# A change to a kernel

A Trainium2 kernel in raw Bass. Each change is traced through the code before it is run; then its result is given, and at the end why.

## The inputs

From the reference program:

~~~python
D_MODEL = 1024
BATCH = 1
SEQ = 512
DEPTH = 2
DEC_BATCH = 8
DEC_SEQ = 1
PAST_LEN = 2048
PAGE_SIZE = 128
EPS = 1e-6
N_SUB = 3
MACARON_W = 0.5
D_FF = 2816
HG_HEADS = 8
HG_KEY = 128
HG_VAL = 128
HG_WIDTH = HG_HEADS * HG_VAL
HG_CHUNK = 64
SSM_HEADS = 16
SSM_HEAD_DIM = 64
SSM_INNER = SSM_HEADS * SSM_HEAD_DIM
SSM_GROUPS = 4
SSM_STATE = 128
SSM_CONV = 4
SSM_CONV_CH = SSM_INNER + 2 * SSM_GROUPS * SSM_STATE
SSM_CHUNK = 64
AB_SIZES = (HG_HEADS * HG_KEY, HG_HEADS * HG_KEY, HG_WIDTH, HG_WIDTH, SSM_INNER, SSM_CONV_CH, SSM_HEADS)
AB_IN = sum(AB_SIZES)
AB_OUT = HG_WIDTH + SSM_INNER
MLA_HEADS = 16
MLA_Q_RANK = 512
MLA_KV_RANK = 256
MLA_NOPE = 128
MLA_ROPE = 64
MLA_V = 128
MLA_SCALE = (MLA_NOPE + MLA_ROPE) ** -0.5
ROPE_THETA = 10000.0
Q_BLOCK = 128
kernel_name = "hgrn2_ssd_mla_macaron_adaln_step"
F32 = jnp.float32
~~~

The reference program's inputs, by name, type and shape:

~~~text
x_prompt: float32 [1, 512, 1024]
x_sample: float32 [8, 1, 1024]
c_prompt: float32 [1, 1024]
c_sample: float32 [8, 1024]
state_hgrn: float32 [8, 8, 128, 128]
state_ssm: float32 [8, 16, 128, 64]
state_conv: float32 [8, 3, 2048]
cache_ckv: float32 [160, 128, 256]
cache_kpe: float32 [160, 128, 64]
page_table: int32 [8, 16]
ada_w: float32 [2, 1024, 9216]
ada_b: float32 [2, 9216]
norm_pre: float32 [2, 3, 1024]
norm_post: float32 [2, 3, 1024]
ffn_wg: float32 [2, 2, 1024, 2816]
ffn_wu: float32 [2, 2, 1024, 2816]
ffn_wd: float32 [2, 2, 2816, 1024]
w_in_ab: float32 [1024, 7184]
w_out_ab: float32 [2048, 1024]
hg_lb_logits: float32 [3, 1024]
hg_norm: float32 [1024]
ssm_conv_w: float32 [4, 2048]
ssm_conv_b: float32 [2048]
ssm_dt_bias: float32 [16]
ssm_a_log: float32 [16]
ssm_d: float32 [16]
ssm_norm: float32 [1024]
mla_w_dq: float32 [1024, 512]
mla_g_q: float32 [512]
mla_w_uq: float32 [512, 3072]
mla_w_dkv: float32 [1024, 320]
mla_g_kv: float32 [256]
mla_w_uk: float32 [256, 16, 128]
mla_w_uv: float32 [256, 16, 128]
mla_w_o: float32 [2048, 1024]
~~~

## The kernel

This version passes the check below. Parts that the changes do not touch are left out, as marked.

~~~python
from contextlib import ExitStack
import numpy as np
# ... lines 3 to 8 stand in the diff
AX_X = mybir.AxisListType.X
P = 128
D = 1024
DC = D // P
NP_ = 512
NB = 8
T = NP_ + NB
HT = T // 2
FC = 2816 // P
NSEQ = 1 + NB
# ... lines 19 to 21 left out
NCH = NP_ // CH
LEVELS = (64, 32, 16, 8, 4, 2, 1)
HG = 8
# ... lines 25 to 28 left out
RC = 2
ROPE = 64
# ... lines 31 to 33 left out
QR_ = 32
QUARTERS = P // QR_
PAGE_W = 4 * PAGE + 64
# ... lines 37 to 54 stand in the diff
    put("reset", np.tile((np.arange(NP_) % CH != 0), (P, 1)))
    sel = np.zeros((NB, NB, P))
    sel[np.arange(NB), np.arange(NB)] = 1
    put("sel", sel)
    sel16 = np.zeros((16, 16, P))
    sel16[np.arange(16), np.arange(16)] = 1
    put("sel16", sel16)
    put("causal", (r[:, None] <= r[None, :]).astype(np.float32))
    put("neg", np.where(r[None, :] <= r[:, None], 0.0, NEG))
    half = ROPE // 2
    inv = (10000.0 ** (-np.arange(half, dtype=np.float32) / half)).astype(np.float32)
    pos = np.concatenate([np.arange(NP_), np.full(NB, PAST)]).astype(np.float32)
    ang = (inv[:, None] * pos[None]).astype(np.float32)
    put("cos", np.tile(np.cos(ang), (4, 1)))
    put("sin", np.concatenate([-np.sin(ang), np.sin(ang)] * 2))
    perm = np.zeros((P, P))
    perm[(r // ROPE) * ROPE + (r + half) % ROPE, r] = 1
    put("perm", perm)
    put("fold", (r[:, None] % QR_ == r[None, :] % QR_).astype(np.float32))
    own = np.full((QR_, NB, NB), NEG)
    own[:, np.arange(NB), np.arange(NB)] = 0
    put("own", own)
    masks = np.zeros((P, len(LEVELS), P), np.int32)
# ... lines 78 to 84 stand in the diff
    LOADS["mod"] = 0
    n = NMOD // 3
    for layer in range(2):
        for sub in range(3):
            s = layer * 3 + sub
            if sub != 1:
                LOADS["up", s] = n
# ... lines 92 to 104 left out
            LOADS["down", s] = n
# ... lines 106 to 108 left out
def build_program(nc, A, O):
    ctx = ExitStack()
# ... lines 111 to 124 stand in the diff
        GM = sb("post_scale", [P, DC, NSEQ])
        CS = sb("silu_c", [P, DC, QR_])
        W = sb("weight_ring", [P, 2, WS * P])
        AD = sb("ada_chunks", [P, 3 * DC * P])
# ... lines 129 to 138 stand in the diff
                self.t, self.at = t, start
            def take(self, *shape, rows=P):
                n = int(np.prod(shape))
                ap = self.t[0:rows, self.at:self.at + n]
                self.at += n
                assert self.at <= self.t.shape[1], self.at
                if len(shape) == 1:
                    return ap
# ... lines 147 to 155 stand in the diff
        ar = Arena(BIG)
        OC = ar.take(16, T)
# ... lines 158 to 171 left out
        VS = ar.take(P, rows=NB)
        AT = ar.take(NCH, P)
# ... lines 174 to 180 stand in the diff
        ar = Arena(BIG, mix0)
        CW = ar.take(SG_, 4, 5)
# ... lines 183 to 209 left out
        EA = ar.take(GH, NB)
        SS = ar.take(NCH, GH, HD)
# ... lines 212 to 218 stand in the diff
        SUU = CV[:, 0:2, :]
        ar = Arena(BIG, mix0)
# ... lines 221 to 223 left out
        KPE = ar.take(T)
# ... lines 225 to 231 left out
        QR = ar.take(T)
        QP = ar.take(T)
        QN = ar.take(2, T)
# ... lines 235 to 239 left out
        SNB = ar.take(2, 4)
        SRS = ar.take(2, 4)
        SRI = ar.take(2, 4)
        ar = Arena(BIG, mla0)
# ... lines 244 to 246 left out
        PTO = ar.take(QR_, rows=NB)
        DST = ar.take(8)
        ROW = ar.take(QR_ + P, rows=1)
# ... lines 250 to 257 stand in the diff
        TABLE = sb("page_table", [1, NB * NPAGE], I32)
        stage_done = sem("stage_done")
        const_in = sem("const_in")
        wait_passed = sem("wait_passed")
        w_arrived = [sem("w_arrived0"), sem("w_arrived1")]
        w_free = sem("w_free")
        ada_arrived = sem("ada_arrived")
        mod_ready = sem("mod_ready")
        mod_sums = sem("mod_sums")
        mod_copied = sem("mod_copied")
        pre_sq = sem("pre_sq")
        sums_ready = sem("sums_ready")
        var_ready = sem("var_ready")
# ... lines 271 to 277 stand in the diff
        y_taken = sem("y_taken")
        out_stored = sem("out_stored")
        c_exp = sem("c_exp")
        N_FENCES = 32
        vec_in = sem("vec_in")
# ... lines 283 to 359 left out
        m_cks = sem("m_cks")
# ... lines 361 to 395 left out
        def fencer(eng):
            state = [0]
            def fence():
                state[0] += 1
                eng.drain().then_inc(stage_done, 1)
                eng.wait_ge(stage_done, 3 * state[0])
            return fence
        def pair(bank, cols=HT, rows=P):
            return PS[0:rows, bank:bank + 2, 0:cols]
        def two(ap):
            return ap.rearrange("p (a b) -> p a b", a=2)
        def apart(eng):
            eng.sem_inc(wait_passed, 1)
        def w_ready(pe, base, i, jj):
# ... lines 410 to 419 stand in the diff
            sp.dma_start(NPRE[:, :, :], A["norm_pre"]).then_inc(const_in, 16)
            sp.dma_start(NPOST[:, :, :], A["norm_post"]).then_inc(const_in, 16)
            sp.dma_start(TABLE[:, :], A["page_table"]).then_inc(const_in, 16)
            def load(base, i, jj, tiles, src):
                slot = (base + jj) % 2
                sp.wait_ge(w_free, i * 2 + (base + jj + 1))
                sp.dma_start(W[:, slot, 0:tiles * P], src).then_inc(w_arrived[slot], 16)
            def ffn_up(s, f):
                base = LOADS["up", s]
                with sp.Fori(0, FC // 2) as i:
                    for jj in range(2):
                        load(base, i, jj, 2 * DC, A["ffn_gu"][i * 2 + (f * FC + jj)])
            def down(s, src, tiles, first):
                base = LOADS["down", s]
                with sp.Fori(0, DC // 2) as i:
                    for jj in range(2):
                        load(base, i, jj, tiles, src[i * 2 + (first + jj)])
                        if s < 5:
                            sp.wait_ge(mod_sums, i * 2 + ((s + 1) * 8 + jj + 1))
                            sp.dma_start(AD[:, :], A["ada_w"][i * 2 + ((s + 1) * 8 + jj)]).then_inc(ada_arrived, 16)
# ... lines 440 to 442 left out
            for layer in range(2):
# ... lines 444 to 453 left out
                else:
                    base = LOADS["latent"]
# ... lines 456 to 461 left out
                    with sp.Fori(0, NB // 2) as b:
                        for bb in range(2):
                            sp.wait_ge(k_free[bb], b + 1)
                            for pg in range(NPAGE):
                                page = sp.value_load(TABLE[0:1, bass.ds(b * (2 * NPAGE) + (bb * NPAGE + pg), 1)],
                                                     min_val=0, max_val=A["pages"].shape[0] - 1)
                                sp.dma_start(PAGES[bb][pg], A["pages"][page]).then_inc(k_in[bb], 16)
# ... lines 469 to 471 left out
                ffn_up(layer * 3 + 2, layer * 2 + 1)
                down(layer * 3 + 2, A["ffn_wd"], FC, (layer * 2 + 1) * DC)
        @block.gpsimd
        def _(pool):
            pool.sem_inc(s_stored, 1)
            pool.sem_inc(st_ok, 1)
# ... lines 478 to 483 stand in the diff
                pool.dma_start(S0, A["state_hgrn"][h]).then_inc(s_loaded, 16)
                pool.wait_ge(h_s, h + 1)
# ... lines 486 to 491 left out
                pool.sem_inc(s_stored, 1)
            pool.wait_ge(stage_done, 3 * 8)
            for dst, name in ((CW, "conv_w"), (DSK, "ssm_d"), (SNW, "ssm_norm"), (DTW, "w_dt"), (SMS[:, 0:2], "ssm_small")):
                pool.dma_start(dst, A[name]).then_inc(g_in, 16)
            with pool.Fori(0, SG_) as g:
                pool.wait_ge(g_done, g + 1)
                apart(pool)
                pool.dma_start(STC, A["state_conv"][g]).then_inc(st_in, 16)
                pool.dma_start(SM0, A["state_ssm"][g]).then_inc(st_in, 16)
# ... lines 501 to 512 left out
                pool.wait_ge(st_out, g * 80 + 80)
                pool.sem_inc(st_ok, 1)
# ... lines 515 to 520 stand in the diff
            pool.wait_ge(out_stored, 32 * HG + 32)
            pool.wait_ge(stage_done, 3 * N_FENCES)
            pool.dma_start(O["y"], X[:, :, :]).then_inc(out_stored, 16)
            pool.wait_ge(out_stored, 32 * HG + 48)
        @block.tensor
        def _(pe):
            fence = fencer(pe)
            pe.sem_inc(w_free, 2)
            def product(bank, weights, moving, rows=P):
                n = len(weights)
                for k in range(n):
                    for hf in range(2):
                        last = pe.matmul(PS[0:rows, bank + hf, 0:HT], weights[k], moving[k][:, hf * HT:(hf + 1) * HT],
                                         start=(k == 0), stop=(k == n - 1))
# ... lines 535 to 540 stand in the diff
                for k in range(DC):
                    q = k % QUARTERS
                    last = pe.matmul(PS[q * QR_:(q + 1) * QR_, 4, 0:3 * P], CS[:, k, :],
                                     weights[:, k * 3 * P:(k + 1) * 3 * P], start=(k < 4), stop=(k >= 4))
                last.then_inc(mod_sums, 1)
            def mod_fold(s, i, jj):
                pe.wait_ge(mod_copied, i * 2 + (s * 8 + jj + 1))
                for c in range(3):
                    last = pe.matmul(PS[:, 5, c * NSEQ:(c + 1) * NSEQ], MS[:, c * P:(c + 1) * P],
                                     const("fold")[:, 0:NSEQ], start=True, stop=True)
                last.then_inc(mod_ready, 1)
            def modulation():
                with pe.Fori(0, NMOD // 6) as i:
                    for jj in range(2):
                        slot = w_ready(pe, LOADS["mod"], i, jj)
                        mod_sums_of(W[:, slot, :])
                        mod_fold(0, i, jj)
                fence()
            def pre_norm(s):
                pe.wait_ge(pre_sq, DC * (s + 1))
                product(0, [ONES] * DC, rows_of(Y, DC)).then_inc(sums_ready, 1)
                fence()
# ... lines 563 to 577 stand in the diff
                with pe.Fori(0, DC // 2) as i:
                    for jj in range(2):
                        slot = w_ready(pe, base, i, jj)
                        if s < 5:
                            pe.wait_ge(ada_arrived, i * 32 + (16 * (8 * s + jj + 1)))
                            mod_sums_of(AD)
                        pe.wait_ge(y_taken, i * 2 + (s * DC + jj + 1))
                        product(2 * jj, tiles(slot, 0, nk), rows_of(src, nk)).then_inc(y_ready, 1)
                        if s < 5:
                            mod_fold(s + 1, i, jj)
                fence()
            def hgrn():
                fence()
                with pe.Fori(0, HG) as h:
                    pe.wait_ge(h_done, h + 1)
                    slot = w_ready(pe, LOADS["hgrn"], h, 0)
                    product(0, tiles(slot, 0, DC), rows_of(H, DC)).then_inc(h_proj, 1)
                    product(2, tiles(slot, DC, DC), rows_of(H, DC)).then_inc(h_proj, 1)
                    slot = w_ready(pe, LOADS["hgrn"], h, 1)
                    product(4, tiles(slot, DC, DC), rows_of(H, DC)).then_inc(h_proj, 1)
# ... lines 598 to 646 left out
            def ssm():
# ... lines 648 to 656 left out
                with pe.Fori(0, SG_) as g:
                    pe.wait_ge(g_done, g + 1)
                    slot = w_ready(pe, LOADS["ssm"], g, 0)
                    for c in range(3):
                        product(2 * c, tiles(slot, c * DC, DC), rows_of(H, DC)).then_inc(g_proj, 1)
                    slot = w_ready(pe, LOADS["ssm"], g, 1)
# ... lines 663 to 718 left out
                    product(0, [ONES] * 2, rows_of(SUU, 2)).then_inc(g_ss, 1)
                fence()
            def mla():
                base = LOADS["latent"]
                for c in range(4):
                    if c % 2 == 0:
                        slot = w_ready(pe, base, 0, c // 2)
                    product(2 * c, tiles(slot, (c % 2) * DC, DC), rows_of(H, DC)).then_inc(m_proj, 1)
                slot = w_ready(pe, base, 0, 2)
                for c in range(3):
                    pe.wait_ge(m_copy, c + 2)
                    product(2 * (c + 1), tiles(slot, c * DC, DC), rows_of(H, DC)).then_inc(m_proj, 1)
                product(0, [ONES] * 4, rows_of(Y[:, 4:8, :], 4)).then_inc(m_ss, 1)
# ... lines 732 to 737 stand in the diff
                    last = pe.transpose(PS[0:NB, 4, r * P:(r + 1) * P], CKV[:, r, NP_:T], IDENT)
                last.then_inc(m_perm, 1)
                fence()
                def head_pair(i, jj):
                    n = i * 2 + jj
                    slot = w_ready(pe, LOADS["pairs"], i, jj)
                    pe.wait_ge(p_oc, n * 2 + 2)
                    for c in range(3):
                        product(2 * c, tiles(slot, 4 * ((c + 2) % 3), 4), rows_of(CQ, 4)).then_inc(p_q, 1)
                    pe.wait_ge(p_qc, n * 3 + 3)
                    product(0, [const("perm")], [QR]).then_inc(p_perm, 1)
# ... lines 749 to 791 left out
                def decode(b2, bb):
# ... lines 793 to 795 left out
                    for j in range(4):
                        for part in range(4):
                            for q in range(QUARTERS):
# ... lines 799 to 803 left out
                                else:
                                    half = part - RC
                                    pe.matmul(out[:, half * 64:half * 64 + 64], QPB[:, half, :],
                                              page[:, 4 * PAGE:4 * PAGE + 64], start=False, stop=(half == 1))
                    own = PS[0:QR_, 1, 0:NB]
# ... lines 809 to 821 left out
                    pe.matmul(PS[:, 7, 0:1], const("fold"), DST[:, 6:7], start=True, stop=True).then_inc(b_tot, 1)
# ... lines 823 to 839 left out
                for bb in range(2):
                    pe.sem_inc(k_free[bb], 1)
# ... lines 842 to 845 left out
                slot = w_ready(pe, LOADS["uv"], 0, 0)
# ... lines 847 to 852 left out
                pe.sem_inc(w_free, 1)
                slot = w_ready(pe, LOADS["uv"], 0, 1)
                for hh in range(8):
                    for k in range(RC):
                        last = pe.matmul(PS[:, 1, hh * NB:(hh + 1) * NB], W[:, slot, (k * 8 + hh) * P:(k * 8 + hh + 1) * P],
                                         OL[:, k, 8 + hh, :], start=(k == 0), stop=(k == RC - 1))
                last.then_inc(u_o, 1)
# ... lines 860 to 866 stand in the diff
                pre_norm(s)
                if s == 1:
                    hgrn()
                    ssm()
                    down(s, OC, 16)
                elif s == 4:
# ... lines 873 to 880 stand in the diff
            fence = fencer(act)
            def root(q):
                act.wait_ge(var_ready, q)
                act.activation(R[:, :], R[:, :], ACT.Sqrt).then_inc(root_ready, 1)
            def pre_norm(s):
# ... lines 886 to 905 stand in the diff
                    for jj in range(2):
                        act.wait_ge(y_ready, i * 2 + (s * DC + jj + 1))
                        act.sem_inc(w_free, 1)
                        act.activation(two(Y[:, i * 2 + jj, :]), pair(2 * jj), ACT.Copy)
                        act.activation(two(H[:, i * 2 + jj, :]), pair(2 * jj), ACT.Square).then_inc(y_taken, 1)
                fence()
            def hgrn():
# ... lines 913 to 915 left out
                with act.Fori(0, HG) as h:
                    for n, dst in enumerate((E1, E2, E3)):
                        act.wait_ge(h_proj, h * 4 + (n + 1))
                        if n == 1:
                            act.sem_inc(w_free, 1)
                        act.activation(two(dst), pair(2 * n), ACT.Exp, scale=-1.0).then_inc(h_exp, 1)
                    act.wait_ge(h_proj, h * 4 + 4)
                    act.sem_inc(w_free, 1)
                    act.activation(VV.rearrange("p a b -> p (a b)"), PS[:, 6, :], ACT.Copy)
                    act.activation(VS, PS[0:NB, 7, 0:P], ACT.Copy).then_inc(h_v, 1)
# ... lines 926 to 935 left out
                    act.activation(KDT.rearrange("p a b -> p (a b)"), PS[:, 4, :], ACT.Copy).then_inc(h_kdt, 1)
                    act.wait_ge(h_o, h * 2 + 2)
                    act.activation(SQO[:, 0:NP_], PS[:, 6, :], ACT.Square)
                    act.activation(SQO[:, NP_:T], PS[:, 7, 0:NB], ACT.Square).then_inc(h_sq, 1)
# ... lines 940 to 942 left out
                    act.activation(R[:, :], R[:, :], ACT.Exp, scale=-0.5).then_inc(h_r, 1)
                fence()
            def ssm():
# ... lines 946 to 956 left out
                with act.Fori(0, SG_) as g:
# ... lines 958 to 964 left out
                    act.activation(EV.rearrange("p a b -> p (a b)"), CV.rearrange("p a b -> p (a b)"), ACT.Exp,
                                   scale=-1.0).then_inc(g_cexp, 1)
# ... lines 967 to 994 left out
            def mla():
# ... lines 996 to 1014 left out
                with act.Fori(0, MH // 4) as i:
                    for jj in range(2):
                        n = i * 2 + jj
                        for c in range(3):
                            act.wait_ge(p_q, n * 3 + (c + 1))
                            dst = QR if c == 0 else QN[:, c - 1, :]
                            act.activation(two(dst), pair(2 * c), ACT.Copy).then_inc(p_qc, 1)
                        act.wait_ge(p_v, n + 1)
                        act.activation(VT.rearrange("p a b c -> p (a b c)").rearrange("p (a b) -> p a b", a=2),
                                       PS[:, 6:8, :], ACT.Copy).then_inc(p_vc, 1)
                        act.wait_ge(p_k, n + 1)
                        act.sem_inc(w_free, 1)
                        act.activation(KN, PS[:, 4:6, :], ACT.Copy).then_inc(p_kc, 1)
                        for hh in range(2):
                            for qb in range(4):
                                nk = (qb + 1) * P
                                act.wait_ge(p_mx, n * 8 + (hh * 4 + qb + 1))
                                act.activation(PR[:, hh, qb, 0:nk], PS[:, 4 * hh + qb, 0:nk], ACT.Exp,
                                               bias=SNB[:, hh, qb:qb + 1], scale=SCALE,
                                               accum_out=SRS[:, hh, qb:qb + 1]).then_inc(p_pr, 1)
                        for hh in range(2):
# ... lines 1036 to 1043 left out
                            act.activation(OC[:, n * 2 + hh, 0:NP_], PS[:, 4 * hh, :], ACT.Copy).then_inc(p_oc, 1)
                fence()
                with act.Fori(0, NB // 2) as b2:
                    for bb in range(2):
                        b = b2 * 2 + bb
                        act.wait_ge(b_mx, b + 1)
                        act.activation(PD.rearrange("p a b -> p (a b)"), PS[:, 0, :], ACT.Exp, bias=DST[:, 3:4],
                                       scale=SCALE, accum_out=DST[:, 4:5])
# ... lines 1052 to 1056 left out
                        act.activation(PTO, PS[0:NB, 5, 0:QR_], ACT.Copy).then_inc(b_ptc, 1)
                        act.wait_ge(b_o, b + 1)
                        act.sem_inc(k_free[bb], 1)
                fence()
                act.wait_ge(u_o, 2)
                for n in range(2):
# ... lines 1063 to 1069 stand in the diff
            for s in range(6):
                pre_norm(s)
                if s == 1:
                    hgrn()
                    ssm()
# ... lines 1075 to 1082 stand in the diff
            fence = fencer(dve)
            tt, ts, stt = dve.tensor_tensor, dve.tensor_scalar, dve.scalar_tensor_tensor
# ... lines 1085 to 1090 stand in the diff
            def bcast(ap, axis, n):
                ap = ap.unsqueeze(axis)
# ... lines 1093 to 1110 stand in the diff
                dve.wait_ge(root_ready, q)
                dve.reciprocal(R[:, :], R[:, :])
                dve.drain()
            def pre_norm(s):
                ts(AM[:, :, :], MOD[:, DC:2 * DC, :], 1.0, None, ALU.add)
                ts(GM[:, :, :], MOD[:, 2 * DC:3 * DC, :], 1.0 if s % 3 == 1 else 0.5, None, ALU.mult)
# ... lines 1117 to 1129 stand in the diff
                tt(Y[:, :, NP_:T], Y[:, :, NP_:T], GM[:, :, 1:NSEQ], ALU.mult)
                for c in range(DC):
                    stt(Y[:, c, 0:NP_], Y[:, c, 0:NP_], GM[:, c, 0:1], R[:, 0:NP_], ALU.mult, ALU.mult)
                dve.drain()
                tt(Y[:, :, NP_:T], Y[:, :, NP_:T], bcast(R[:, NP_:T], 1, DC), ALU.mult)
                for c in range(DC):
                    tt(X[:, c, 0:NP_], X[:, c, 0:NP_], Y[:, c, 0:NP_], ALU.add)
# ... lines 1137 to 1148 stand in the diff
                dve.drain()
# ... lines 1150 to 1156 stand in the diff
                dve.drain()
                tt(LB, LB, bcast(LMX, 1, 3), ALU.subtract).then_inc(lb_exp, 1)
                dve.wait_ge(lb_exp, 2)
                tt(LMX, LB[:, 0, :], LB[:, 1, :], ALU.add)
                dve.drain()
                tt(LMX, LMX, LB[:, 2, :], ALU.add)
# ... lines 1163 to 1169 left out
                with dve.Fori(0, HG) as h:
# ... lines 1171 to 1180 left out
                    ts(FG, E2R, HP[:, 1:2], HP[:, 0:1], ALU.mult, ALU.add).then_inc(h_f, 1)
# ... lines 1182 to 1188 left out
                    dve.tensor_tensor_scan(BB, const("reset"), EB, 0.0, ALU.mult, ALU.add)
                    dve.drain().then_inc(h_d, 1)
                    B4 = BB.rearrange("p (a b) -> p a b", b=CH)
                    tt(KD.rearrange("p (a b) -> p a b", b=CH), B4[:, :, CH - 1:CH].to_broadcast([P, NCH, CH]), B4,
                       ALU.subtract).then_inc(h_d, 1)
                    for n, m in enumerate(LEVELS):
# ... lines 1195 to 1198 left out
                        tt(d[:, :, 0, :], ref, b[:, :, 0, :], ALU.subtract).then_inc(h_d, 1)
# ... lines 1200 to 1218 left out
                    ident = bcast(IDENT, 1, NCH)
                    for n in range(1 + len(LEVELS)):
                        dve.wait_ge(h_p, h * 8 + (n + 1))
                        src = PS[:, n % 4, :].rearrange("p (a b) -> p a b", a=NCH)
# ... lines 1223 to 1248 left out
            def ssm():
# ... lines 1250 to 1265 left out
                dve.tensor_tensor_scan(LA[:, 0:NP_], const("reset", 16), DTV[:, 0:NP_], 0.0, ALU.mult, ALU.add)
# ... lines 1267 to 1270 left out
                with dve.Fori(0, SG_) as g:
# ... lines 1272 to 1277 left out
                    dve.tensor_copy(SELG.rearrange("p a b -> p (a b)"), const("sel16", 16)[:, bass.ds(g * (GH * P), GH * P)])
# ... lines 1279 to 1356 left out
                    ts(two(R[:, :]), pair(0), 1.0 / (2 * P), EPS, ALU.mult, ALU.add).then_inc(g_var, 1)
# ... lines 1358 to 1363 left out
            def mla():
                dve.wait_ge(m_ss, 1)
                ts(two(R[:, :]), pair(0), 1.0 / (4 * P), EPS, ALU.mult, ALU.add).then_inc(m_var, 1)
# ... lines 1367 to 1373 stand in the diff
                dve.wait_ge(m_ss, 2)
                ts(two(R[:, :]), pair(0), 1.0 / (RC * P), EPS, ALU.mult, ALU.add).then_inc(m_var, 1)
                dve.wait_ge(m_root, 2)
                dve.reciprocal(R[:, :], R[:, :])
# ... lines 1378 to 1418 left out
                with dve.Fori(0, NB) as b:
# ... lines 1420 to 1433 left out
                    ts(ROW[:, QR_:QR_ + P].rearrange("p (a b) -> p a b", a=QUARTERS),
                       bcast(ROW[:, 0:QR_], 1, QUARTERS), -SCALE, None, ALU.mult).then_inc(b_m, 1)
# ... lines 1436 to 1438 left out
                    tt(DST[:, 6:7], DST[:, 4:5], DST[:, 5:6], ALU.add).then_inc(b_sum, 1)
# ... lines 1440 to 1449 left out
            def rotate(dst):
                bank = 2 if dst is KPE else 0
                tt(two(TMP), pair(bank), two(const("sin")), ALU.mult)
# ... lines 1453 to 1459 stand in the diff
            tt(CS[:, :, 0:NSEQ], CR, CE, ALU.mult).then_inc(c_exp, 1)
            modulation(0)
            for s in range(6):
                pre_norm(s)
                if s == 1:
                    hgrn()
                    ssm()
# ... lines 1467 to 1477 stand in the diff
def _lay_out(v):
# ... lines 1479 to 1485 stand in the diff
    out["ada_w"] = v["ada_w"].reshape(2, DC, P, 24, 3 * P).transpose(0, 3, 2, 1, 4).reshape(48, P, 3 * DC * P)
    out["ada_b"] = v["ada_b"].reshape(6, NMOD, P).transpose(2, 0, 1)
    out["norm_pre"] = v["norm_pre"].reshape(6, DC, P).transpose(2, 0, 1)
    out["norm_post"] = v["norm_post"].reshape(6, DC, P).transpose(2, 0, 1)
    g, u = (v[n].reshape(4, DC, P, FC, P).transpose(0, 3, 2, 1, 4).reshape(4 * FC, P, DC * P)
# ... lines 1491 to 1494 left out
    q, f, i, gate = (_tiled(w[:, n * 1024:(n + 1) * 1024], DC, HG) for n in range(4))
# ... lines 1496 to 1545 left out
def kernel(**inputs):
# ... lines 1547 to 1551 left out
    A = {n: nc.dram_tensor(f"in_{n}", a.shape, _mybir.dt.from_np(a.dtype), kind="ExternalInput").ap()
# ... lines 1553 to 1560 left out
    def rows(a):
# ... lines 1562 to 1571 left out
~~~

## The check

Each version is built for the chip and then run in the instruction-level simulator with its race detector on. The run must end, and the outputs must be finite and agree with the reference within bounds. A version can fail by a data race, a semaphore race, a deadlock, NaN or inf, wrong values, a read of memory that it has not written, or a refusal by the build. The simulator fills memory that was never written with NaN and refuses most reads of bytes that still belong to an earlier tile.

## Change 1, to the kernel above

~~~diff
--- before.py
+++ after.py
@@ -3,6 +3,8 @@
 import concourse.bass as bass
 from concourse import mybir
 F32 = mybir.dt.float32
+F32R = mybir.dt.float32r
+BF16 = mybir.dt.bfloat16
 I32 = mybir.dt.int32
 ALU = mybir.AluOpType
 ACT = mybir.ActivationFunctionType
@@ -37,18 +39,21 @@
 SCALE = float((128 + 64) ** -0.5)
 NEG = -1e30
 _COLS = {}
-_at = 0
-for _name, _n in (("ident", P), ("ones", P), ("reset", NP_), ("sel", NB * P), ("sel16", 16 * P), ("causal", P),
-                  ("neg", P), ("cos", T), ("sin", T), ("perm", P), ("own", NB * NB),
-                  ("fold", P)):
-    _COLS[_name] = (_at, _at + _n)
-    _at += _n
-N_CONST = _at
+_WIDTH = []
+for _table, _entries in enumerate((
+        (("ident", P), ("ones", P), ("fold", P)),
+        (("reset", NP_), ("sel", NB * P), ("sel16", 16 * P), ("causal", P), ("neg", P), ("cos", T), ("sin", T),
+         ("perm", P), ("own", NB * NB)))):
+    _at = 0
+    for _name, _n in _entries:
+        _COLS[_name] = (_table, _at, _at + _n)
+        _at += _n
+    _WIDTH.append(_at)
 def constants():
-    t = np.zeros((P, N_CONST), np.float32)
+    tables = [np.zeros((P, n), np.float32) for n in _WIDTH]
     def put(name, a):
-        a0, a1 = _COLS[name]
-        t[:a.shape[0], a0:a1] = a.reshape(a.shape[0], a1 - a0)
+        t, a0, a1 = _COLS[name]
+        tables[t][:a.shape[0], a0:a1] = a.reshape(a.shape[0], a1 - a0)
     r = np.arange(P)
     put("ident", np.eye(P))
     put("ones", np.ones((P, P)))
@@ -78,7 +83,7 @@
     s, u = r[:, None], r[None, :]
     for n, m in enumerate(LEVELS):
         masks[:, n] = (s // (2 * m) == u // (2 * m)) & ((s // m) % 2 == 0) & ((u // m) % 2 == 1)
-    return t, masks
+    return tables[0], tables[1], masks
 WS = 24
 LOADS = {}
 def _plan():
@@ -111,14 +116,20 @@
     with ctx:
         def sb(name, shape, dt=F32):
             return ctx.enter_context(nc.sbuf_tensor(name, shape, dt))
+        def shared(name, width, *layouts):
+            seen = []
+            for layout in layouts:
+                with ExitStack() as inner:
+                    seen.append([inner.enter_context(nc.sbuf_tensor(n, shape, dt)) for n, shape, dt in layout])
+            return [sb(name, [P, width])] + seen
         def sem(name):
             return ctx.enter_context(nc.semaphore(name))
         PS = ctx.enter_context(nc.psum_tensor("PS", [P, 8, 512], F32))
-        CT = sb("consts", [P, N_CONST])
-        MSK = sb("level_masks", [P, len(LEVELS), P], I32)
+        CT = sb("consts", [P, _WIDTH[0]])
         X = sb("residual", [P, DC, T])
-        H = sb("hidden", [P, DC, T])
-        Y = sb("sub_out", [P, DC, T])
+        H, (HB, HL) = shared("hidden", DC * T, [("hid_bf", [P, DC, T], BF16), ("hid_rest", [P, DC, T], BF16)])
+        Y, (HH,) = shared("sub_out", DC * T, [("hid_hi", [P, DC, T], F32R)])
+        H, Y = (t[:, :].rearrange("p (a b) -> p a b", a=DC) for t in (H, Y))
         R = sb("inv_rms", [P, T])
         MOD = sb("modulation", [P, NMOD, NSEQ])
         AM = sb("pre_scale", [P, DC, NSEQ])
@@ -129,10 +140,18 @@
         ADB = sb("ada_bias", [P, 6, NMOD])
         NPRE = sb("norm_pre", [P, 6, DC])
         NPOST = sb("norm_post", [P, 6, DC])
-        BIG = sb("arena", [P, 23600])
+        PARTS, (WH, WB, WL_, SILU), (CT2, MSK) = shared(
+            "weight_parts", _WIDTH[1] + len(LEVELS) * P,
+            [("w_hi", [P, 2, DC * P], F32R), ("w_bf", [P, 2, DC * P], BF16), ("w_rest", [P, 2, DC * P], BF16),
+             ("gate", [P, 2, T], F32)],
+            [("mixer_consts", [P, _WIDTH[1]], F32), ("level_masks", [P, len(LEVELS), P], I32)])
+        BIG, (GH_, GB, GL, MST) = shared(
+            "arena", 23600,
+            [("gu_hi", [P, FC, T], F32R), ("gu_bf", [P, FC, T], BF16), ("gu_rest", [P, FC, T], BF16),
+             ("mod_space", [P, 3 * P + 2 * DC * NSEQ], F32)])
         def const(name, rows=P):
-            a0, a1 = _COLS[name]
-            return CT[0:rows, a0:a1]
+            table, a0, a1 = _COLS[name]
+            return (CT, CT2)[table][0:rows, a0:a1]
         IDENT, ONES = const("ident"), const("ones")
         class Arena:
             def __init__(self, t, start=0):
@@ -147,9 +166,8 @@
                 names = "abcd"[:len(shape)]
                 return ap.rearrange(f"p ({' '.join(names)}) -> p {' '.join(names)}",
                                     **{k: v for k, v in zip(names, shape)})
-        ar = Arena(BIG)
-        GU = ar.take(FC, T)
-        SILU = ar.take(2, T)
+        NORMED = Arena(BIG).take(DC, T)
+        ar = Arena(MST)
         MS = ar.take(3 * P)
         CR = ar.take(DC, NSEQ)
         CE = ar.take(DC, NSEQ)
@@ -174,7 +192,7 @@
         ST = ar.take(NCH, P)
         SQO = ar.take(T)
         RH = ar.take(T)
-        yar = Arena(Y[:].rearrange("p a b -> p (a b)"))
+        yar = Arena(Y.rearrange("p a b -> p (a b)"))
         DL = yar.take(len(LEVELS), NP_)
         S0 = ar.take(NB, P)
         VK = ar.take(NB, P)
@@ -212,7 +230,7 @@
         ssm_e = ar.at
         EV = ar.take(4, T)
         SEG = EV[:, :, 0:NP_]
-        yar = Arena(Y[:].rearrange("p a b -> p (a b)"))
+        yar = Arena(Y.rearrange("p a b -> p (a b)"))
         SM0 = yar.take(NB, GH, HD)
         CEX = yar.take(GH, NP_)
         YV = GZ
@@ -250,8 +268,8 @@
         PD = ar.take(4, PAGE)
         PDO = ar.take(NB, rows=QR_)
         OP = ar.take(RC * P)
-        har = Arena(H[:].rearrange("p a b -> p (a b)"))
-        yar = Arena(Y[:].rearrange("p a b -> p (a b)"))
+        har = Arena(H.rearrange("p a b -> p (a b)"))
+        yar = Arena(Y.rearrange("p a b -> p (a b)"))
         PAGES = [[ar.take(PAGE_W) for _ in range(NPAGE)],
                  [har.take(PAGE_W) for _ in range(7)] + [yar.take(PAGE_W) for _ in range(7)]
                  + [ar.take(PAGE_W) for _ in range(2)]]
@@ -271,7 +289,9 @@
         root_ready = sem("root_ready")
         xr_ready = sem("xr_ready")
         hid_ready = sem("hid_ready")
-        gu_ready = sem("gu_ready")
+        w_hi_ready = sem("w_hi_ready")
+        w_rest_ready = sem("w_rest_ready")
+        part_done = sem("part_done")
         silu_ready = sem("silu_ready")
         gu_taken = sem("gu_taken")
         y_ready = sem("y_ready")
@@ -410,10 +430,35 @@
             slot = (base + jj) % 2
             pe.wait_ge(w_arrived[slot], i * 16 + 16 * ((base + jj) // 2 + 1))
             return slot
+        UP_G, DOWN_G = 2, -(-FC // DC)
+        FFN_G = FC * UP_G + DC * DOWN_G
+        def group(f, down, i, jj, j):
+            per = DOWN_G if down else UP_G
+            fixed = f * FFN_G + (FC * UP_G if down else 0) + jj * per + j
+            return i * (2 * per) + fixed if not isinstance(i, int) else 2 * per * i + fixed, fixed % 2
+        def tiles_in(down, j):
+            return min(DC, FC - j * DC) if down else DC
+        def staggered(eng, down, cut, finish, begin=None):
+            loads, groups = (DC, DOWN_G) if down else (FC, UP_G)
+            def step(i, jj, more):
+                if begin:
+                    begin(i, jj)
+                for j in range(2, groups):
+                    cut(i, jj, j)
+                if more:
+                    for j in range(2):
+                        cut(i, jj + 1, j)
+                finish(i, jj)
+            for j in range(2):
+                cut(0, 0, j)
+            with eng.Fori(0, loads // 2 - 1) as i:
+                for jj in range(2):
+                    step(i, jj, True)
+            for jj in range(2):
+                step(loads // 2 - 1, jj, jj == 0)
         @block.sync
         def _(sp):
             sp.dma_start(CT[:, :], A["const"]).then_inc(const_in, 16)
-            sp.dma_start(MSK[:, :, :], A["masks"]).then_inc(const_in, 16)
             sp.dma_start(X[:, :, :], A["x"]).then_inc(const_in, 16)
             sp.dma_start(CR, A["c"]).then_inc(const_in, 16)
             sp.dma_start(ADB[:, :, :], A["ada_b"]).then_inc(const_in, 16)
@@ -478,6 +523,8 @@
             pool.wait_ge(stage_done, 3 * 5)
             pool.dma_start(LB, A["lb_logits"]).then_inc(vec_in, 16)
             pool.dma_start(HVEC[:, 2, :], A["hg_norm"]).then_inc(vec_in, 16)
+            pool.dma_start(CT2[:, :], A["mixer_const"]).then_inc(vec_in, 16)
+            pool.dma_start(MSK[:, :, :], A["masks"]).then_inc(vec_in, 16)
             with pool.Fori(0, HG) as h:
                 pool.wait_ge(h_done, h + 1)
                 apart(pool)
@@ -515,6 +562,7 @@
             pool.wait_ge(stage_done, 3 * 21)
             pool.dma_start(GQ, A["mla_gq"]).then_inc(m_cks, 16)
             pool.dma_start(GKV, A["mla_gkv"]).then_inc(m_cks, 16)
+            pool.dma_start(CT2[:, :], A["mixer_const"]).then_inc(m_cks, 16)
             pool.wait_ge(m_norm, 3)
             pool.dma_start(O["ckv"], CKV).then_inc(out_stored, 16)
             pool.dma_start(O["kpe"], KPE[0:ROPE, :]).then_inc(out_stored, 16)
@@ -535,6 +583,17 @@
                 return last
             def tiles(slot, first, n):
                 return [W[:, slot, (first + k) * P:(first + k + 1) * P] for k in range(n)]
+            def product_of_parts(bank, buf, n, first, hi, bf, rest, start, stop):
+                for k in range(n):
+                    cols = slice(k * P, (k + 1) * P)
+                    for hf in range(2):
+                        out = PS[:, bank + hf, 0:HT]
+                        half = slice(hf * HT, (hf + 1) * HT)
+                        pe.matmul(out, WH[:, buf, cols], hi[:, first + k, half], start=start and k == 0, stop=False)
+                        pe.matmul(out, WB[:, buf, cols], rest[:, first + k, half], start=False, stop=False)
+                        last = pe.matmul(out, WL_[:, buf, cols], bf[:, first + k, half], start=False,
+                                         stop=stop and k == n - 1)
+                return last
             def rows_of(buf, n):
                 return [buf[:, k, :] for k in range(n)]
             def mod_sums_of(weights):
@@ -563,15 +622,30 @@
             def post_norm(s):
                 product(0, [ONES] * DC, rows_of(H, DC)).then_inc(sums_ready, 1)
                 fence()
-            def ffn_up(s, n):
-                base = LOADS["up", s]
+            def ffn_up(f):
                 with pe.Fori(0, FC // 2) as i:
                     for jj in range(2):
-                        slot = w_ready(pe, base, i, jj)
-                        pe.wait_ge(gu_taken, i * 2 + (n * FC + jj + 1))
-                        product(4 * jj, tiles(slot, 0, DC), rows_of(H, DC))
-                        last = product(4 * jj + 2, tiles(slot, DC, DC), rows_of(H, DC))
-                        last.then_inc(gu_ready, 1)
+                        pe.wait_ge(gu_taken, i * 2 + (f * FC + jj + 1))
+                        for j in range(UP_G):
+                            g, buf = group(f, False, i, jj, j)
+                            pe.wait_ge(w_rest_ready, g + 1)
+                            product_of_parts(4 * jj + 2 * j, buf, DC, 0, HH, HB, HL, True, True)\
+                                .then_inc(part_done, 1)
+                fence()
+            def ffn_down(s, f):
+                with pe.Fori(0, DC // 2) as i:
+                    for jj in range(2):
+                        if s < 5:
+                            pe.wait_ge(ada_arrived, i * 32 + (16 * (8 * s + jj + 1)))
+                            mod_sums_of(AD)
+                        pe.wait_ge(y_taken, i * 2 + (s * DC + jj + 1))
+                        for j in range(DOWN_G):
+                            g, buf = group(f, True, i, jj, j)
+                            pe.wait_ge(w_rest_ready, g + 1)
+                            product_of_parts(2 * jj, buf, tiles_in(True, j), j * DC, GH_, GB, GL, j == 0,
+                                             j == DOWN_G - 1).then_inc(part_done, 1)
+                        if s < 5:
+                            mod_fold(s + 1, i, jj)
                 fence()
             def down(s, src, nk):
                 base = LOADS["down", s]
@@ -732,6 +806,7 @@
                 pe.wait_ge(m_copy, 7)
                 pe.wait_ge(m_var, 1)
                 product(0, [ONES] * 2, rows_of(QN, 2)).then_inc(m_ss, 1)
+                pe.wait_ge(m_cks, 48)
                 product(2, [const("perm")], [QR]).then_inc(m_perm, 1)
                 pe.wait_ge(m_norm, 2)
                 for r in range(RC):
@@ -860,7 +935,7 @@
                 pe.wait_ge(u_o, 2)
                 pe.sem_inc(w_free, 1)
                 fence()
-            pe.wait_ge(const_in, 128)
+            pe.wait_ge(const_in, 112)
             pe.wait_ge(c_exp, 2)
             modulation()
             for s in range(6):
@@ -873,8 +948,9 @@
                     mla()
                     down(s, OC, 16)
                 else:
-                    ffn_up(s, (0, None, 1, 2, None, 3)[s])
-                    down(s, GU, FC)
+                    f = (0, None, 1, 2, None, 3)[s]
+                    ffn_up(f)
+                    ffn_down(s, f)
                 post_norm(s)
         @block.scalar
         def _(act):
@@ -886,20 +962,39 @@
                 for c in range(DC):
                     act.activation(Y[:, c, :], X[:, c, :], ACT.Square).then_inc(pre_sq, 1)
                 root(2 * s + 1)
+                dst = H if s % 3 == 1 else NORMED
                 for c in range(DC):
                     act.wait_ge(xr_ready, s * DC + c + 1)
-                    act.activation(H[:, c, 0:NP_], H[:, c, 0:NP_], ACT.Identity, bias=MOD[:, c, 0:1],
-                                   scale=AM[:, c, 0:1])
+                    act.activation(dst[:, c, 0:NP_], dst[:, c, 0:NP_], ACT.Identity, bias=MOD[:, c, 0:1],
+                                   scale=AM[:, c, 0:1]).then_inc(hid_ready, 1)
                 fence()
             def post_norm(s):
                 root(2 * s + 2)
                 fence()
-            def ffn_up(n):
-                with act.Fori(0, FC // 2) as i:
-                    for jj in range(2):
-                        act.wait_ge(gu_ready, i * 2 + (n * FC + jj + 1))
-                        act.sem_inc(w_free, 1)
-                        act.activation(two(SILU[:, jj, :]), pair(4 * jj), ACT.Silu).then_inc(silu_ready, 1)
+            def ffn_cut(f, down, base):
+                def cut(i, jj, j):
+                    slot = (base + jj) % 2
+                    if j == 0:
+                        w_ready(act, base, i, jj)
+                    g, buf = group(f, down, i, jj, j)
+                    n = tiles_in(down, j) * P
+                    src = W[:, slot, j * DC * P:j * DC * P + n]
+                    act.wait_ge(part_done, g + 1)
+                    act.activation(WB[:, buf, 0:n], src, ACT.Copy)
+                    act.activation(WH[:, buf, 0:n], src, ACT.Copy).then_inc(w_hi_ready, 1)
+                return cut
+            def ffn_up(s, f):
+                def finish(i, jj):
+                    act.wait_ge(part_done, group(f, False, i, jj, UP_G - 1)[0] + 3)
+                    act.activation(two(SILU[:, jj, :]), pair(4 * jj), ACT.Silu).then_inc(silu_ready, 1)
+                staggered(act, False, ffn_cut(f, False, LOADS["up", s]), finish)
+                fence()
+            def ffn_down(s, f):
+                def finish(i, jj):
+                    act.wait_ge(part_done, group(f, True, i, jj, DOWN_G - 1)[0] + 3)
+                    act.activation(two(Y[:, i * 2 + jj, :]), pair(2 * jj), ACT.Copy)
+                    act.activation(two(H[:, i * 2 + jj, :]), pair(2 * jj), ACT.Square).then_inc(y_taken, 1)
+                staggered(act, True, ffn_cut(f, True, LOADS["down", s]), finish)
                 fence()
             def down(s):
                 with act.Fori(0, DC // 2) as i:
@@ -1063,7 +1158,7 @@
                     act.activation(OC[:, 8 * n:8 * n + 8, NP_:T],
                                    PS[:, n, 0:8 * NB].rearrange("p (a b) -> p a b", a=8), ACT.Copy)
                 fence()
-            act.wait_ge(const_in, 128)
+            act.wait_ge(const_in, 112)
             act.activation(CE.rearrange("p a b -> p (a b)"), CR.rearrange("p a b -> p (a b)"),
                            ACT.Exp, scale=-1.0).then_inc(c_exp, 1)
             fence()
@@ -1075,8 +1170,11 @@
                 elif s == 4:
                     mla()
                 else:
-                    ffn_up((0, None, 1, 2, None, 3)[s])
-                down(s)
+                    f = (0, None, 1, 2, None, 3)[s]
+                    ffn_up(s, f)
+                    ffn_down(s, f)
+                if s % 3 == 1:
+                    down(s)
                 post_norm(s)
         @block.vector
         def _(dve):
@@ -1085,6 +1183,7 @@
             dve.sem_inc(mod_sums, 1)
             dve.sem_inc(gu_taken, 2)
             dve.sem_inc(y_taken, 2)
+            dve.sem_inc(part_done, 2)
             dve.sem_inc(p_oc, 2)
             dve.sem_inc(h_done, 1)
             dve.sem_inc(h_ptk, 4)
@@ -1093,18 +1192,33 @@
                 shape = list(ap.shape)
                 shape[axis] = n
                 return ap.to_broadcast(shape)
+            def mod_copy(s, i, jj):
+                dve.wait_ge(mod_sums, i * 2 + (s * 8 + jj + 2))
+                if s == 0:
+                    dve.sem_inc(w_free, 1)
+                dve.tensor_copy(MS, PS[:, 4, 0:3 * P]).then_inc(mod_copied, 1)
+            def mod_bias(s, i, jj):
+                dve.wait_ge(mod_ready, i * 2 + (s * 8 + jj + 1))
+                start = i * 6 + 3 * jj
+                tt(MOD[:, bass.ds(start, 3), :], PS[:, 5, 0:3 * NSEQ].rearrange("p (a b) -> p a b", a=3),
+                   bcast(ADB[:, s, bass.ds(start, 3)], 2, NSEQ), ALU.add)
             def modulation(s):
                 with dve.Fori(0, NMOD // 6) as i:
                     for jj in range(2):
-                        dve.wait_ge(mod_sums, i * 2 + (s * 8 + jj + 2))
-                        if s == 0:
-                            dve.sem_inc(w_free, 1)
-                        dve.tensor_copy(MS, PS[:, 4, 0:3 * P]).then_inc(mod_copied, 1)
-                        dve.wait_ge(mod_ready, i * 2 + (s * 8 + jj + 1))
-                        tt(MOD[:, bass.ds(i * 6 + 3 * jj, 3), :],
-                           PS[:, 5, 0:3 * NSEQ].rearrange("p (a b) -> p a b", a=3),
-                           bcast(ADB[:, s, bass.ds(i * 6 + 3 * jj, 3)], 2, NSEQ), ALU.add)
-                fence()
+                        mod_copy(s, i, jj)
+                        mod_bias(s, i, jj)
+                fence()
+            def ffn_cut(f, down, base):
+                def cut(i, jj, j):
+                    slot = (base + jj) % 2
+                    g, buf = group(f, down, i, jj, j)
+                    n = tiles_in(down, j) * P
+                    dve.wait_ge(w_hi_ready, g + 1)
+                    tt(WL_[:, buf, 0:n], W[:, slot, j * DC * P:j * DC * P + n], WH[:, buf, 0:n].bitcast(F32),
+                       ALU.subtract).then_inc(w_rest_ready, 1)
+                    if j == (DOWN_G if down else UP_G) - 1:
+                        dve.drain().then_inc(w_free, 1)
+                return cut
             def inv_rms(q, width):
                 dve.wait_ge(sums_ready, q)
                 ts(two(R[:, :]), pair(0), 1.0 / width, EPS, ALU.mult, ALU.add).then_inc(var_ready, 1)
@@ -1117,13 +1231,22 @@
                 dve.drain()
                 tt(AM[:, :, :], AM[:, :, :], bcast(NPRE[:, s, :], 2, NSEQ), ALU.mult)
                 tt(GM[:, :, :], GM[:, :, :], bcast(NPOST[:, s, :], 2, NSEQ), ALU.mult)
+                dst = H if s % 3 == 1 else NORMED
                 inv_rms(2 * s + 1, D)
                 for c in range(DC):
-                    tt(H[:, c, :], X[:, c, :], R[:, :], ALU.mult).then_inc(xr_ready, 1)
-                dve.drain()
-                tt(H[:, :, NP_:T], H[:, :, NP_:T], AM[:, :, 1:NSEQ], ALU.mult)
-                dve.drain()
-                tt(H[:, :, NP_:T], H[:, :, NP_:T], MOD[:, 0:DC, 1:NSEQ], ALU.add)
+                    tt(dst[:, c, :], X[:, c, :], R[:, :], ALU.mult).then_inc(xr_ready, 1)
+                dve.drain()
+                tt(dst[:, :, NP_:T], dst[:, :, NP_:T], AM[:, :, 1:NSEQ], ALU.mult)
+                dve.drain()
+                tt(dst[:, :, NP_:T], dst[:, :, NP_:T], MOD[:, 0:DC, 1:NSEQ], ALU.add)
+                if s % 3 != 1:
+                    dve.drain()
+                    for c in range(DC):
+                        dve.wait_ge(hid_ready, s * DC + c + 1)
+                        dve.tensor_copy(HH[:, c, :], NORMED[:, c, :])
+                        dve.tensor_copy(HB[:, c, :], NORMED[:, c, :])
+                    dve.drain()
+                    tt(HL[:, :, :], NORMED, HH[:, :, :].bitcast(F32), ALU.subtract)
                 fence()
             def post_norm(s):
                 inv_rms(2 * s + 2, D)
@@ -1137,12 +1260,27 @@
                 dve.drain()
                 tt(X[:, :, NP_:T], X[:, :, NP_:T], Y[:, :, NP_:T], ALU.add)
                 fence()
-            def ffn_up(n):
-                with dve.Fori(0, FC // 2) as i:
-                    for jj in range(2):
-                        dve.wait_ge(silu_ready, i * 2 + (n * FC + jj + 1))
-                        tt(two(GU[:, i * 2 + jj, :]), pair(4 * jj + 2), two(SILU[:, jj, :]),
-                           ALU.mult).then_inc(gu_taken, 1)
+            def ffn_up(s, f):
+                def finish(i, jj):
+                    n = i * 2 + jj
+                    dve.wait_ge(silu_ready, n + (f * FC + 1))
+                    gu = SILU[:, jj, :]
+                    tt(two(gu), pair(4 * jj + 2), two(gu), ALU.mult).then_inc(gu_taken, 1)
+                    dve.drain()
+                    dve.tensor_copy(GB[:, n, :], gu)
+                    dve.tensor_copy(GH_[:, n, :], gu)
+                    dve.drain()
+                    tt(GL[:, n, :], gu, GH_[:, n, :].bitcast(F32), ALU.subtract)
+                staggered(dve, False, ffn_cut(f, False, LOADS["up", s]), finish)
+                fence()
+            def ffn_down(s, f):
+                def begin(i, jj):
+                    if s < 5:
+                        mod_copy(s + 1, i, jj)
+                def finish(i, jj):
+                    if s < 5:
+                        mod_bias(s + 1, i, jj)
+                staggered(dve, True, ffn_cut(f, True, LOADS["down", s]), finish, begin)
                 fence()
             def sigmoid(e):
                 ts(e, e, 1.0, None, ALU.add)
@@ -1150,7 +1288,7 @@
                 dve.reciprocal(e, e)
                 dve.drain()
             def hgrn():
-                dve.wait_ge(vec_in, 32)
+                dve.wait_ge(vec_in, 64)
                 tt(LMX, LB[:, 0, :], LB[:, 1, :], ALU.max)
                 dve.drain()
                 tt(LMX, LMX, LB[:, 2, :], ALU.max)
@@ -1367,7 +1505,7 @@
                 dve.wait_ge(m_root, 1)
                 dve.reciprocal(R[:, :], R[:, :])
                 dve.drain()
-                dve.wait_ge(m_cks, 32)
+                dve.wait_ge(m_cks, 48)
                 for c in range(4):
                     stt(CQ[:, c, :], CQ[:, c, :], GQ[:, c:c + 1], R[:, :], ALU.mult, ALU.mult)
                 dve.drain().then_inc(m_norm, 1)
@@ -1453,7 +1591,7 @@
                 tt(dst, QR, const("cos"), ALU.mult)
                 dve.drain()
                 return tt(dst, dst, TMP, ALU.add)
-            dve.wait_ge(const_in, 128)
+            dve.wait_ge(const_in, 112)
             dve.wait_ge(c_exp, 1)
             dve.memset(CS[:, :, :], 0.0)
             sigmoid(CE)
@@ -1467,11 +1605,11 @@
                 elif s == 4:
                     mla()
                 else:
-                    ffn_up((0, None, 1, 2, None, 3)[s])
-                if s < 5:
+                    f = (0, None, 1, 2, None, 3)[s]
+                    ffn_up(s, f)
+                    ffn_down(s, f)
+                if s % 3 == 1:
                     modulation(s + 1)
-                else:
-                    fence()
                 post_norm(s)
 def _tiled(w, k, n):
     return w.reshape(k, P, n, P).transpose(2, 1, 0, 3)
@@ -1479,7 +1617,7 @@
     cat = np.concatenate
     c = np.ascontiguousarray
     out = {}
-    out["const"], out["masks"] = constants()
+    out["const"], out["mixer_const"], out["masks"] = constants()
     x = cat([v["x_prompt"][0], v["x_sample"][:, 0]])
     out["x"] = x.T.reshape(DC, P, T).transpose(1, 0, 2)
     out["c"] = cat([v["c_prompt"], v["c_sample"]]).T.reshape(DC, P, NSEQ).transpose(1, 0, 2)
~~~

### Trace

Step 1. Hunks in order.
- Dtypes F32R and BF16 are added; constants split into CT (384 columns) and CT2 (5072), with a new input `mixer_const`.
- `shared` overlays: HB/HL on H, HH on Y, WH/WB/WL_/SILU and CT2/MSK on PARTS, GH_/GB/GL/MST on BIG. NORMED is BIG 0..4160; MS, CR and CE move to MST.
- Semaphores: `gu_ready` goes; `w_hi_ready`, `w_rest_ready`, `part_done` come.
- `group` and `staggered` are added.
- SP drops the mask load; Pool loads CT2 and MSK at stage 15 and CT2 at stage 63.
- PE, ACT and DVE get split FFN products; `const_in`, `vec_in` and `m_cks` thresholds change.
- DVE splits `modulation` into `mod_copy` and `mod_bias`.

Step 2. Do the layouts fit? Columns of table 1: 512+1024+2048+128+128+520+520+128+64 = 5072. PARTS is 5072+896 = 5968 words, 23872 bytes. FFN layout: 8192+4096+4096+4160 = 20544. Mixer layout: 20288+3584 = 23872, exact. H: 8320+8320 = 16640, exact. BIG is 94400; 45760+22880+22880+2112 = 93632. Total before: (5456+896)*4 = 25408; now 1536+23872 = 25408, so there is no growth. The overlay relies on a tensor released by `with ExitStack() as inner` giving its space back to `sb(name, [P, width])`, which is what the language describes on leaving a context.

Step 3. Do the fences still pair? Per FFN sub-layer PE has pre, up, down, post; ACT and DVE have the same four, with `ffn_down`'s fence standing for the old `modulation`/`fence()`. Mixers keep `down`/`modulation(s + 1)`. Thus s=0 ends at fence 5. From the end: 32 total, s=5 takes 4, s=4 takes 7 (pre, four in MLA, down, post), so 21 ends s=3. Pool's `3 * 5` and `3 * 21` both fall after the last reader of WH/WB/WL_/SILU. The CT2 load does not overwrite live weights.

Step 4. Who reads CT2 before it lands? hgrn's DVE waits `vec_in, 64`: four DMAs of 16. In MLA three DMAs give 48; DVE waits 48, and PE waits 48 before `const("perm")`. MSK is not reloaded for MLA, and no printed MLA line reads it. `const_in` has seven loads, 112. PE's uses of `sel` in the mixers are left out; the verdict does not guess at them.

Step 5. Do group numbers and buffers agree? FFN_G = 44+24 = 68; down base is 44. `fixed % 2` is the parity of g, since `2 * per` is even. Calling `cut(i, 2, j)` gives fixed+2*per, the same as (i+1, 0); `w_ready` with jj=2 adds 16 to the same slot, also the next trip. `part_done` starts at 2; after group k it is k+3. ACT waits `g + 1`, so g-2 is finished: right for two buffers. `finish` waits g+3, its own group. Trips: up runs Fori 10 plus steps (10,0), (10,1), with `more` true only for jj 0, giving 44 groups; down runs Fori 3 plus two steps, 24 groups.

Step 6. Deadlock in up? Middle n=5: ACT cuts (6,0) after PE's (5,0), then (6,1) after (5,1), then Silu(5). PE's (5,0) needs `gu_taken` from trip 3 and cuts made in step 4. Load 6 needs load 4 released; DVE does `dve.drain().then_inc(w_free, 1)` in cut (4,1), in step 3. Nothing points forward.

Step 7. Deadlock in down, with modulation? SP sends load n, waits for mod_sums n-1, sends AD n, then load n+1. PE at n: AD n, sums, groups (n,0), (n,1) cut in step n-1, group (n,2) cut in step n. DVE step n first waits mod_sums n, which PE issues before its groups, then cuts (n,2), (n+1,0), (n+1,1), then `mod_bias`. PE's `mod_fold` waits only for `mod_copied` n. Y release for n is finish(n-2), earlier on ACT. Last trip n=7: no next cut. It terminates.

Step 8. MS and banks 4 and 5: sums n+1 follow `mod_fold(n)`, which waited for the copy out of bank 4. Fold n+1 waits for `mod_copied` n+1, issued by DVE after bias n, so bank 5 is safe on a FIFO engine. MS rewritten for n+1 follows `mod_ready` n.

Step 9. SILU is released by nothing explicit: `gu_taken` fires before GB, GH_ and GL are made from `gu`. Can ACT's Silu(n+2) overwrite it? That needs PE group (n+2,1), hence w_rest of (n+2,0), which DVE emits in step n+1, after finish(n). The Trainium skill (PSUM page) states that VectorE's queue is strict FIFO. The late reads are covered. The read-after-write of `gu` and GH_ has drains between.

Step 10. W release: DVE's drain covers its own reads; ACT's two copies precede `w_hi_ready`, on which DVE waited. Only DVE releases W during the FFN, so w_free counts one per load. PE reads WH and WB after w_rest, transitively after ACT.

Step 11. pre_norm: NORMED halves come from ACT (columns 0..511) and DVE (512..519); DVE drains and waits `hid_ready` s*8+c+1, and ACT gives eight in every s. HH overwrites the squares in Y only after `sums_ready`. NORMED is never read after the fence, so GH_ may reuse it; finish in down writes Y and H after HH, HB and HL are dead.

Step 12. Operands: F32R by F32R, bf16 by bf16; the rests are written as BF16 by an elementwise subtract, not an accumulation. One start per bank (k=0 of the first part, j=0 in down), then accumulation; 260 columns fit a bank. hi*hi + bf*rest + rest*bf drops only the rest*rest term. Errors stay small.

Step 13. GB and GL reach BIG columns 11440..22880, beyond the old 12864 used by FFN. Could a last mixer store still be reading there? ssm's tail and the waits on `st_ok` are left out; Pool waits for `st_out`, but the engine-side wait is unseen. This stays an open risk, not a finding.

Step 14. No printed line gives a fault. The riskiest new access is Silu(n+2) writing SILU while its product is still being split; `dve.wait_ge(w_hi_ready, g + 1)` followed by the subtract's `then_inc(w_rest_ready, 1)`, placed after finish(n), closes it. The residual doubt is BIG's wider reuse against unseen DMA waits. Forecast: the version should pass.

Verdict before the run: it passes the check (chance of passing: 71 in 100).

### Result

The version deadlocked.

~~~text
DeadlockException: Deadlock detected!
simulate(): machine quiescent with 6 timeline(s) still parked — deadlock:
  Core 0: PE waits for SP, SP waits for ACT, ACT waits for PE.
  The program has branches, so an instruction said to be still to come may never run.
  Core 0: PE is stuck at I-8956 (FusedRegOps, just before kernel.py:602): w_arrived0 (Sem103) is 512 and must be >= 528. SP I-224 (DMACopy, kernel.py:471) adds 16 on each pass of its loop, and SP is stuck in that loop at I-8795; 11 more instructions would add to it.
  Core 0: SP is stuck at I-8795 (FusedRegOps, just before kernel.py:471): w_free (Sem105) is 64 and must be >= 65. ACT I-5613 (EventSemaphore, just before kernel.py:1004) would add 1, but ACT is stuck at it; 34 more instructions would add to it.
  Core 0: ACT is stuck at I-5613 (EventSemaphore, just before kernel.py:1004): y_ready (Sem121) is 2 and must be >= 9. PE I-2530 (Matmult, kernel.py:581) adds 1 on each pass of its loop, and PE is stuck in that loop at I-8956; 3 more instructions would add to it.
  Core 0: PL is stuck at I-1309 (DMACopy, kernel.py:563): stage_done (Sem100) is 33 and must be >= 63. ACT I-5642 (Drain, just before kernel.py:960) would add 1, but comes 13 instructions after I-5613, where ACT is stuck; 62 more instructions would add to it.
  Core 0: DVE is stuck at I-7414 (TensorCopy, kernel.py:1199): mod_sums (Sem108) is 19 and must be >= 20. PE I-2493 (Matmult, kernel.py:602) adds 1 on each pass of its loop, and PE is stuck in that loop at I-8956; 7 more instructions would add to it.
~~~

## Trying a fix

ACT is parked with `y_ready` at 2 and 9 required. That is `act.wait_ge(y_ready, i * 2 + (s * DC + jj + 1))` in `down` at s=1, i=0, jj=0: 0+8+0+1. The base `s * DC` assumes eight increments from every earlier sub-layer. The change moved the FFN products to `ffn_down`, which signals `part_done`, so s=0 adds nothing and the 2 are PE's first mixer products. ACT never releases W: SP wants `w_free` 65 and has 64, PE wants `w_arrived0` 528 and has 512, and DVE, with `mod_sums` 19 of 20, waits behind PE. A repair must count mixer products alone: base 0 at s=1 and 8 at s=4, which is `s // 3 * DC`. Extra increments in `ffn_down` would be signals without a waiter. `y_taken` keeps `s * DC`, since `ffn_down` on ACT still increments it.

~~~diff
--- before.py
+++ after.py
@@ -1000,5 +1000,5 @@
                 with act.Fori(0, DC // 2) as i:
                     for jj in range(2):
-                        act.wait_ge(y_ready, i * 2 + (s * DC + jj + 1))
+                        act.wait_ge(y_ready, i * 2 + (s // 3 * DC + jj + 1))
                         act.sem_inc(w_free, 1)
                         act.activation(two(Y[:, i * 2 + jj, :]), pair(2 * jj), ACT.Copy)
~~~

ACT now waits for 1 to 8 at s=1 and 9 to 16 at s=4, exactly the sixteen increments of the two mixers, so W is released and SP and PE proceed. No space or other count changes. The remaining risk is code not yet reached: the FFN after a mixer, which reuses BIG more widely against stores in left-out lines, the second CT2 load at stage 63, and final accuracy. The FFN of s=0 has already run, which favours passing. Chance of passing: 80 in 100.

The patched version passed the check.

The run confirms that the wait's base was the fault and that no second one was hidden behind it in this check; the patched version was not run on a chip. The patch cures the fault: the threshold now matches the products that still signal. It adds no wait and gives up no part of the change. The words "A repair must count mixer products alone" were too strict: one increment of `y_ready` per load from PE's `ffn_down` would also have met the old base (not run). Nor would those increments all have been "signals without a waiter": ACT's waits at s=1 and s=4 would have counted the ones from s=0, s=2 and s=3, and only those of s=5 would have had no wait after them.

## Why change 1 failed

The deciding rule comes from the code: a `wait_ge` can pass only when the increments that have already landed, together with those from instructions that can still run, add up to its count. In the first kernel every sub-layer ran PE `down`, whose `product(...).then_inc(y_ready, 1)` kept the producers in step with the base of ACT's wait. A chip would hang on the same unsatisfiable wait (not run).

The trace in hindsight. Step 3 passed the mixers with "Mixers keep `down`/`modulation(s + 1)`" after counting only fences, as if unchanged text kept its counts. Step 7 argued termination for `ffn_down` alone, and step 1 listed `gu_ready` as removed without noting that four of the six sub-layers had stopped signalling `y_ready` too. So step 14's "No printed line gives a fault" was false. Step 12's "drops only the rest*rest term" was also false, though not the cause here: `WB` and `HB` are bf16 copies of the full values, not of the hi parts, and the rests are rounded to bf16, so the cross terms carry rounding errors too.

The printed lines were enough. ACT's wait in `down` is an unedited line, and PE's new `ffn_down` never names `y_ready`. Putting s = 1 into the wait shows a first threshold above all that the sub-layer can supply.

Step 13's open risk about BIG is not the reported failure, and the patched version passes with that layout.

To carry over. When a change routes some iterations around a routine that increments a running semaphore, recheck every remaining wait whose threshold assumes all iterations pass through it, including waits in unedited lines, and either change the threshold or restore the increments.
